# A change to a kernel

A Trainium2 kernel in Tile. Each change is traced through the code before it is run; then its result is given, and at the end why.

## The inputs

From the reference program:

~~~python
D_MODEL = 1024
BATCH = 1
SEQ = 2048
DEPTH = 1
D_PLE = 256
A_HEADS = 4
A_DK = 128
A_DV = 128
A_WIDTH = A_HEADS * A_DK
B_HEADS = 8
B_DH = 64
B_WIDTH = B_HEADS * B_DH
D_MIX = A_WIDTH + B_WIDTH
IN_WIDTHS = (A_WIDTH, A_WIDTH, A_HEADS * A_DV, A_HEADS * A_DV,
             B_WIDTH, B_WIDTH, B_WIDTH, B_WIDTH)
D_IN = sum(IN_WIDTHS)
CHUNK = 64
Q_BLOCK = 128
EPS = 1e-6
kernel_name = "hymba_hgrn2_stickbreaking_trunk"
_first_inputs = setup_inputs
_narrow_inputs = setup_inputs
_drawn_inputs = setup_inputs
def setup_inputs(seed: int = 0) -> dict:
    key = jax.random.key(seed)
    ks = jax.random.split(key, 14)
    f32 = jnp.float32
    nrm = lambda k, shape, s: jax.random.normal(k, shape, f32) * s
    return {
        "x": nrm(ks[0], (BATCH, SEQ, D_MODEL), 1.0),
        "p": nrm(ks[1], (DEPTH, BATCH, SEQ, D_PLE), 1.0),
        "norm_mix": 1.0 + nrm(ks[2], (DEPTH, D_MODEL), 0.02),
        "w_in": nrm(ks[3], (DEPTH, D_MODEL, D_IN), D_MODEL ** -0.5),
        "a_out_norm": 1.0 + nrm(ks[4], (DEPTH, A_HEADS * A_DV), 0.02),
        "b_out_norm": 1.0 + nrm(ks[5], (DEPTH, B_WIDTH), 0.02),
        "w_out": nrm(ks[6], (DEPTH, D_MIX, D_MODEL), 0.5 * D_MIX ** -0.5),
        "lb_logits": nrm(ks[7], (DEPTH, A_WIDTH), 0.1),
        "ple_gate_norm": 1.0 + nrm(ks[8], (DEPTH, D_MODEL), 0.02),
        "w_ple_gate": nrm(ks[9], (DEPTH, D_MODEL, D_MODEL), D_MODEL ** -0.5),
        "w_ple_proj": nrm(ks[10], (DEPTH, D_PLE, D_MODEL), D_PLE ** -0.5),
        "ple_post_norm": 1.0 + nrm(ks[11], (DEPTH, D_MODEL), 0.02),
        "final_norm": 1.0 + nrm(ks[12], (D_MODEL,), 0.02),
    }
def setup_inputs(seed=0):
    import zlib
    import numpy as np
    out = dict(_first_inputs(seed))
    spreads = {}
    factors = {}
    for name, (base, spread) in spreads.items():
        noise = np.random.default_rng([zlib.crc32(name.encode()), seed]).standard_normal(out[name].shape)
        drawn = base * np.exp(spread * noise) if base else spread * noise
        out[name] = __import__('jax').numpy.asarray(drawn.astype(out[name].dtype))
    for name, factor in factors.items():
        out[name] = (out[name] * factor).astype(out[name].dtype)
    return out
def setup_inputs(seed=0):
    out = dict(_narrow_inputs(seed))
    wider = {'norm_mix': 7.94,
     'a_out_norm': 12.0,
     'b_out_norm': 12.0,
     'ple_gate_norm': 12.0,
     'ple_post_norm': 6.91,
     'final_norm': 3.25}
    for name, times in wider.items():
        mean = out[name].mean()
        out[name] = (mean + times * (out[name] - mean)).astype(out[name].dtype)
    return out
def setup_inputs(seed=0):
    import zlib
    import numpy as np
    out = dict(_drawn_inputs(seed))
    spreads = {}
    factors = {}
    for name, (base, spread) in spreads.items():
        noise = np.random.default_rng([zlib.crc32(name.encode()), seed]).standard_normal(out[name].shape)
        drawn = base * np.exp(spread * noise) if base else spread * noise
        out[name] = __import__('jax').numpy.asarray(drawn.astype(out[name].dtype))
    for name, factor in factors.items():
        out[name] = (out[name] * factor).astype(out[name].dtype)
    return out
~~~

## The kernel

This version passes the check below. Parts that the changes do not touch are left out, as marked.

~~~python
from contextlib import ExitStack
import concourse.bass as bass
import concourse.tile as tile
from concourse import mybir
from concourse.masks import make_identity
from concourse._compat import with_exitstack
F32 = mybir.dt.float32
F16 = mybir.dt.float16
I32 = mybir.dt.int32
AF = mybir.ActivationFunctionType
ALU = mybir.AluOpType
PSUM = bass.MemoryType.PSUM
DRAM = bass.MemoryType.DRAM
P = 128
D = 1024
KD = D // P
CH = 512
EPS = 1e-6
NLEV = 7
WIN = 3
SX, SW, SY, SQ, SK, SV, SKB, SQF, SS, SA, SH, SP = 6, 4, 1, 1, 1, 2, 8, 2, 0, 10, 0, 1
def p2(e):
    return float(2.0 ** e)
# ... lines 24 to 30 left out
):
    nc = tc.nc
    S = x_nat.shape[0]
    NB = S // P
    NC = S // CH
    CB = CH // P
    W1 = WIN * P + 1
    AX = mybir.AxisListType.X
    cst = ctx.enter_context(tc.tile_pool(name="cst", bufs=1))
    xpool = ctx.enter_context(tc.tile_pool(name="xpool", bufs=1))
    wpool = ctx.enter_context(tc.tile_pool(name="wpool", bufs=2))
    kv = ctx.enter_context(tc.tile_pool(name="kv", bufs=1))
    wk = ctx.enter_context(tc.tile_pool(name="wk", bufs=1))
    dram = ctx.enter_context(tc.tile_pool(name="dram", bufs=1, space=DRAM))
    ps_pj = ctx.enter_context(tc.tile_pool(name="ps_pj", bufs=2, space=PSUM))
    ps_a = ctx.enter_context(tc.tile_pool(name="ps_a", bufs=4, space=PSUM))
    ps_o = ctx.enter_context(tc.tile_pool(name="ps_o", bufs=1, space=PSUM))
    ps_t = ctx.enter_context(tc.tile_pool(name="ps_t", bufs=1, space=PSUM))
    def b2(name, shape=(P, CH), dt=F32):
        return wk.tile(list(shape), dt, name=name, tag="b2", bufs=12)
    def e3(name, shape):
        return wk.tile(list(shape), F32, name=name, tag="e3", bufs=6)
    def s1(name, shape=(P, CH)):
        return wk.tile(list(shape), F16, name=name, tag="s1", bufs=22)
    def raw(name, shape=(P, CH)):
        return wk.tile(list(shape), F32, name=name, tag="raw", bufs=6)
    def pa(name, shape=(P, CH)):
        return ps_a.tile(list(shape), F32, name=name, tag="a")
    def split(hi, lo, src, scale):
        nc.scalar.activation(hi, src, AF.Copy, scale=scale)
        nc.vector.scalar_tensor_tensor(lo, src, scale, hi, op0=ALU.mult, op1=ALU.subtract)
    def rsqrt(ss, n, scale, eps, post=1.0):
        v = wk.tile([P, n], F32, name="rs_v", tag=f"rs_v{n}", bufs=2)
        y = wk.tile([P, n], F32, name="rs_y", tag=f"rs_y{n}", bufs=4)
        t = wk.tile([P, n], F32, name="rs_t", tag=f"rs_t{n}", bufs=2)
        nc.vector.tensor_scalar(v, ss, scale, eps, op0=ALU.mult, op1=ALU.add)
        nc.vector.tensor_scalar(t.bitcast(I32), v.bitcast(I32), 1, None, op0=ALU.arith_shift_right)
        nc.vector.tensor_scalar(y.bitcast(I32), t.bitcast(I32), -1, 0x5F3759DF, op0=ALU.mult, op1=ALU.add)
        for it in range(3):
            nc.vector.tensor_tensor(t, y, y, op=ALU.mult)
            nc.vector.scalar_tensor_tensor(t, t, -0.5, v, op0=ALU.mult, op1=ALU.mult)
            nc.vector.scalar_tensor_tensor(y, t, 1.5, y, op0=ALU.add, op1=ALU.mult)
        if post != 1.0:
            nc.vector.tensor_scalar(y, y, post, None, op0=ALU.mult)
        return y
    def small(name, n, bufs=4):
        return wk.tile([P, n], F32, name=name, tag=name, bufs=bufs)
    ident = cst.tile([P, P], F32, name="ident")
    make_identity(nc, ident)
    ones = cst.tile([P, P], F32, name="ones")
    nc.gpsimd.memset(ones, p2(SX))
    gm = cst.tile([P, KD], F32, name="gm")
    gy = cst.tile([P, KD], F32, name="gy")
    gg = cst.tile([P, KD], F32, name="gg")
# ... lines 85 to 87 left out
    lb = cst.tile([P, 4], F32, name="lb")
    nc.scalar.dma_start(lb, lb_l)
    oml = cst.tile([P, 4], F32, name="oml")
    flag = cst.tile([P, 2], F32, name="flag")
    nc.gpsimd.memset(flag, 0.0)
    dt_ = lambda name, shape, dt=F16: dram.tile(shape, dt, name=name)
# ... lines 94 to 98 left out
    class Weights:
        def __init__(self, src, gain, pool, tags):
            self.src, self.gain = src, gain
            self.h = pool.tile([P, KD, CH], F16, name="wh", tag=tags[0])
            self.l = pool.tile([P, KD, CH], F16, name="wl", tag=tags[1])
            self.r = {}
        def load(self, k):
            self.r[k] = raw("wr")
            nc.sync.dma_start(self.r[k], self.src[:, k, :])
        def split(self, k):
            g = self.gain[:, k : k + 1]
            nc.scalar.activation(self.h[:, k, :], self.r[k], AF.Copy, scale=g)
            nc.vector.scalar_tensor_tensor(self.l[:, k, :], self.r[k], g, self.h[:, k, :], op0=ALU.mult, op1=ALU.subtract)
        def prepare(self, ks):
            for k in ks:
                self.load(k)
                self.split(k)
# ... lines 116 to 120 left out
    def w_new(n):
        if n < 9:
            ws[n] = Weights(w_in[n], gm, wpool, ("wh", "wl")) if n < 8 else Weights(w_out[0], gy, wpool, ("wh", "wl"))
        else:
            src, gain = {9: (w_out[1], gy), 10: (w_gate[0], gg), 11: (w_gate[1], gg)}[n]
            c = NC - 1 - (n - 9)
            tags = (f"xh{c}", f"xl{c}") if c >= 1 else (f"xe{n}h", f"xe{n}l")
            ws[n] = Weights(src, gain, xpool, tags)
    clock = [0.0]
    def mm(out_, lhsT, rhs, start, stop):
        nc.tensor.matmul(out_, lhsT, rhs, start=start, stop=stop)
        clock[0] += rhs.free_size() / 2400.0 + 0.003
    def mm3(out_, pairs):
        for n, (x_, y_) in enumerate(pairs):
            mm(out_, x_, y_, n == 0, n == len(pairs) - 1)
    def tr(out_, in_):
        nc.tensor.transpose(out_, in_, ident)
        clock[0] += 0.109
    class Task:
        def __init__(self, gen, after=0.0):
            self.gen, self.ready = gen, clock[0] + after
    tasks = []
    def spawn(gen, after=0.0):
        tasks.append(Task(gen, after))
    def step_tasks():
        for t in tasks:
            if t.ready <= clock[0]:
                try:
                    t.ready = clock[0] + next(t.gen)
                    t.ready = max(t.ready, clock[0])
                except StopIteration:
                    tasks.remove(t)
                return True
        return False
    def run(stream):
        for _ in stream:
            while step_tasks():
                pass
    def drain():
        while tasks:
            if not step_tasks():
                clock[0] = min(t.ready for t in tasks)
    xh, xl = {}, {}
    def prep_x(c, extra=None):
        ss = small("ssx", CB, 2)
        hs_ = small("ssx2", 2 * CB, 2)
        xt = {}
        def load_t(k):
            if k < KD:
                xt[k] = raw("xt")
                nc.sync.dma_start(xt[k], x_t[c, :, k, :])
        for b in range(CB):
            for hf in range(2):
                xn = raw("xn")
                nc.sync.dma_start(xn, x_nat[c * CH + b * P : c * CH + (b + 1) * P, hf * CH : (hf + 1) * CH])
                junk = s1("junk")
                nc.scalar.activation(junk, xn, AF.Square, accum_out=hs_[:, 2 * b + hf : 2 * b + hf + 1])
            yield 0.5
        load_t(0)
        load_t(1)
        nc.vector.tensor_reduce(ss, hs_.rearrange("p (b h) -> p b h", h=2), axis=AX, op=ALU.add)
        r = rsqrt(ss, CB, 1.0 / D, EPS)
        dgs = []
        for b in range(CB):
            dg = wk.tile([P, P], F32, name="dg", tag="dg", bufs=2)
            nc.vector.tensor_scalar(dg, ident, r[:, b : b + 1], None, op0=ALU.mult)
            if b == 0:
                yield 3.0
                bc = pa("bc")
            nc.tensor.matmul(bc[:, b * P : (b + 1) * P], ones, dg, start=True, stop=True)
        bcs = b2("bcs")
        nc.scalar.copy(bcs, bc)
        xh[c] = xpool.tile([P, KD, CH], F16, name="xh", tag=f"xh{c}")
        xl[c] = xpool.tile([P, KD, CH], F16, name="xl", tag=f"xl{c}")
        for k in range(KD):
            load_t(k + 2)
            if extra is not None:
                extra(k)
            xs = b2("xs")
            nc.vector.tensor_tensor(xs, xt[k], bcs, op=ALU.mult)
            nc.scalar.copy(xh[c][:, k, :], xs)
            (nc.gpsimd if k % 2 else nc.vector).tensor_tensor(xl[c][:, k, :], xs, xh[c][:, k, :], op=ALU.subtract)
            yield 1.2
    w_new(0)
    for _ in prep_x(NC - 1, lambda k: ws[0].prepare([k])):
        pass
    sm = cst.tile([P, 4], F32, name="sm")
    tot = cst.tile([P, 4], F32, name="tot")
# ... lines 209 to 214 left out
    masks = cst.tile([P, NLEV, 64], F32, name="masks")
    nc.gpsimd.memset(masks, 1.0)
    for lv in range(NLEV):
        B = 1 << lv
# ... lines 219 to 223 left out
    reset = cst.tile([P, 2, W1], F32, name="reset")
# ... lines 225 to 227 left out
    UN = p2(-SX - SW)
    def passes(w, c):
        for k in range(KD):
            for a, b in ((w.h, xh[c]), (w.h, xl[c]), (w.l, xh[c])):
                yield k, a, b
    def proj_t(w, c, cols, res):
        pss = [ps_pj.tile([P, CH], F32, name="pj", tag="pj") for _ in cols]
        for n, (k, a, b) in enumerate(passes(w, c)):
            for ps, col in zip(pss, cols):
                mm(ps, a[:, k, col : col + P], b[:, k, :], n == 0, n == 3 * KD - 1)
            if n % 3 == 2:
                yield
        res.extend(pss)
    def proj_n(w, c, half, res):
        ps = ps_pj.tile([P, 2, 256], F32, name="pj", tag="pj")
        for i in range(2):
            b0 = (half * 2 + i) * P
            for n, (k, a, b) in enumerate(passes(w, c)):
                mm(ps[:, i, :], b[:, k, b0 : b0 + P], a[:, k, 256:512], n == 0, n == 3 * KD - 1)
                if n % 6 == 5:
                    yield
        res.append(ps)
    def y_out(y, eg, c):
        tp = ps_t.tile([P, CH], F32, name="tp", tag="t")
        for b in range(CB):
            tr(tp[:, b * P : (b + 1) * P], y[:, b, :])
        yh, yl = s1("yh"), s1("yl")
        split(yh, yl, tp, p2(SY))
        nc.sync.dma_start(yh_d[c, :, eg, :], yh)
        nc.sync.dma_start(yl_d[c, :, eg, :], yl)
    def gate_silu(gs, ps, half):
        sg = wk.tile([P, 2, P], F32, name="sg", tag="sg", bufs=2)
        nc.scalar.activation(sg, ps[:, :, P:256], AF.Sigmoid, scale=UN)
        nc.vector.scalar_tensor_tensor(gs[:, 2 * half : 2 * half + 2, :], ps[:, :, P:256], UN, sg, op0=ALU.mult, op1=ALU.mult)
    pending = {}
    kvt = {}
    def two_tiles(u, w, c, use):
        if u == 0:
            res = []
            yield from proj_t(w, c, [0, P], res)
            for i in range(2):
                use(i, res[i])
        else:
            for i in range(2):
                res = []
                yield from proj_t(w, c, [i * P], res)
                use(i, res[0])
    def proj_A(u, g, h, c):
        w = ws[g]
        k_, f_, q_ = b2("k_"), b2("f_"), b2("q_")
        def use(i, ps):
            if i == 0:
                nc.scalar.activation(k_, ps, AF.Sigmoid, scale=-UN)
                nc.vector.tensor_scalar(k_, k_, oml[:, h : h + 1], None, op0=ALU.mult)
                nc.vector.tensor_scalar(f_, k_, -1.0, 1.0, op0=ALU.mult, op1=ALU.add)
            else:
                sq = b2("sq")
                nc.scalar.activation(sq, ps, AF.Sigmoid, scale=UN)
                nc.vector.scalar_tensor_tensor(q_, ps, UN, sq, op0=ALU.mult, op1=ALU.mult)
        yield from two_tiles(u, w, c, use)
        vh, vl = s1("vh", (P, CB, P)), s1("vl", (P, CB, P))
        gs = b2("gs", (P, CB, P))
        for half in range(2):
            res = []
            yield from proj_n(w, c, half, res)
            s2 = slice(2 * half, 2 * half + 2)
            split(vh[:, s2, :], vl[:, s2, :], res[0][:, :, 0:P], UN * p2(SV))
            gate_silu(gs, res[0], half)
        spawn(mix_A(h, c, k_, f_, q_, vh, vl, gs))
    def proj_B(u, g, pr, c):
        w = ws[g]
        if c == NC - 1:
            t = [kv.tile([P, KD * CH], F16, name="bkv", tag=f"bkv{i}") for i in range(2)]
            kvt["k"] = [a[:, 0:S] for a in t]
            kvt["v"] = [a[:, S : 2 * S].rearrange("p (b d) -> p b d", d=P) for a in t]
        kt = dict(kvt)
        cs = slice(c * CH, (c + 1) * CH)
        qh, ql = s1("bqh"), s1("bql")
        def use(i, ps):
            if i == 0:
                split(qh, ql, ps, UN * p2(SQ))
            else:
                split(kt["k"][0][:, cs], kt["k"][1][:, cs], ps, UN * p2(SK))
        yield from two_tiles(u, w, c, use)
        gs = b2("gs", (P, CB, P))
        for half in range(2):
            res = []
            yield from proj_n(w, c, half, res)
            s2 = slice(c * CB + 2 * half, c * CB + 2 * half + 2)
            split(kt["v"][0][:, s2, :], kt["v"][1][:, s2, :], res[0][:, :, 0:P], UN * p2(SV))
            gate_silu(gs, res[0], half)
        nc.sync.dma_start(qh_d[pr, :, cs], qh)
        nc.sync.dma_start(ql_d[pr, :, cs], ql)
        nc.sync.dma_start(gs_d[pr, :, cs], gs.rearrange("p b d -> p (b d)"))
        if c == 0:
# ... lines 323 to 325 left out
            nc.sync.dma_start(vl_d[pr], kt["v"][1])
        spawn(mix_B(pr, c, qh, ql, kt, gs))
    state = {}
    def mix_A(h, c, k_, f_, q_, vh, vl, gs):
        sc = b2("sc", (P, CB, P))
        nc.gpsimd.memset(sc, 0.0)
        kp = [(s1("kp"), s1("kp")) for i in range(2)]
        for t in kp[0]:
            nc.gpsimd.memset(t, 0.0)
        qh, ql = s1("qh"), s1("ql")
        split(qh, ql, q_, p2(SQF))
        split(kp[1][0], kp[1][1], k_, p2(SKB))
        nc.gpsimd.tensor_tensor(q_, q_, f_, op=ALU.mult)
        v4 = lambda t, B: t.rearrange("p (n h b) -> p n h b", h=2, b=B)
        q3 = lambda t, B: t.rearrange("p (n b) -> p n b", b=B)
        T = {0: f_}
        qc = {}
        def parts(lv):
            B = 1 << lv
            qc[lv] = s1("qch", (P, CH // 2)), s1("qcl", (P, CH // 2))
            split(q3(qc[lv][0], B), q3(qc[lv][1], B), v4(q_, B)[:, :, 0, :], p2(SQF))
            if lv > 0:
                kh, kl = kp[(lv + 1) % 2]
                split(v4(kh, B)[:, :, 1, :], v4(kl, B)[:, :, 1, :], v4(k_, B)[:, :, 1, :], p2(SKB))
        def update(lv):
            B = 1 << lv
            nb = CH // (2 * B)
            T2 = T[lv].rearrange("p (n h) -> p n h", h=2)
            bcast = lambda i: T2[:, :, i : i + 1].broadcast_to([P, nb, B])
            nc.vector.tensor_tensor(v4(q_, B)[:, :, 0, :], v4(q_, B)[:, :, 0, :], bcast(1), op=ALU.mult)
            nc.gpsimd.tensor_tensor(v4(k_, B)[:, :, 1, :], v4(k_, B)[:, :, 1, :], bcast(0), op=ALU.mult)
            T[lv + 1] = wk.tile([P, nb], F32, name="Tn", tag=f"T{lv}")
            nc.vector.tensor_tensor(T[lv + 1], T2[:, :, 0], T2[:, :, 1], op=ALU.mult)
# ... lines 359 to 368 left out
        for lv in range(NLEV):
            B = 1 << lv
# ... lines 371 to 383 left out
            else:
                for b in range(CB):
                    nc.vector.copy_predicated(dst[:, b], q3(msk, B), q3(lps[:, b], B))
            if lv + 1 < NLEV:
                parts(lv + 1)
                update(lv + 1)
            yield 1.8
        qh, ql = s1("qh"), s1("ql")
        split(qh, ql, q_, p2(SQF))
        sch, scl = s1("sch", (P, CB, P)), s1("scl", (P, CB, P))
        split(sch, scl, sc, p2(SS - SQF - SKB))
        kt = pa("kt", (P, CB, P))
        for b in range(CB):
            tr(kt[:, b, :], k_[:, b * P : (b + 1) * P])
        kth, ktl = s1("kth", (P, CB, P)), s1("ktl", (P, CB, P))
        split(kth, ktl, kt, p2(SKB))
        yield 1.8
        sp = ps_t.tile([P, CB, P], F32, name="sp", tag="t")
        for b in reversed(range(CB)):
            mm3(sp[:, b, :], [(kth[:, b, :], vh[:, b, :]), (kth[:, b, :], vl[:, b, :]), (ktl[:, b, :], vh[:, b, :])])
        op = ps_o.tile([P, CB, P], F32, name="op", tag="o")
        first = c == NC - 1
        if first:
            state[h] = wk.tile([P, P], F32, name="st_")
        st_ = state[h]
        ss = small("ssA", CB)
        for b in reversed(range(CB)):
# ... lines 411 to 415 left out
            else:
                sh = wk.tile([P, P], F16, name="sh", bufs=2)
                sl = wk.tile([P, P], F16, name="sl", bufs=2)
                split(sh, sl, st_, p2(SS - SQF - SKB))
                pairs += [(qh[:, r_], sh), (qh[:, r_], sl), (ql[:, r_], sh)]
                nc.vector.scalar_tensor_tensor(st_, st_, T[NLEV][:, b : b + 1], sp[:, b, :], op0=ALU.mult, op1=ALU.add)
                yield 1.2
            mm3(op[:, b, :], pairs)
            junk = s1("junkA", (P, P))
            nc.scalar.activation(junk, op[:, b, :], AF.Square, accum_out=ss[:, b : b + 1])
        r = rsqrt(ss, CB, 1.0 / P, EPS * p2(2 * (SS + SV)))
        y = b2("y", (P, CB, P))
        for b in range(CB):
            nc.vector.scalar_tensor_tensor(y[:, b, :], op[:, b, :], r[:, b : b + 1], gs[:, b, :], op0=ALU.mult, op1=ALU.mult)
        yield 5.0
        y_out(y, h, c)
        done(h, c)
    ZS = p2(-SQ - SK) / 8.0
    def mix_B(pr, c, qh, ql, kt, gs):
        op = ps_o.tile([P, CB, 2, 64], F32, name="op", tag="o")
        left = [CB]
        def block(b):
            bg = c * CB + b
            n_ = min(WIN, NB - bg)
            w_ = n_ * P
            win = slice(bg * P, bg * P + w_)
            s1_ = slice(b * P, (b + 1) * P)
            kh, kl = kt["k"]
            sg, f = e3("sgB", (P, 2, WIN * P)), e3("fB", (P, 2, W1))
            nc.gpsimd.memset(f[:, :, 0:1], 0.0)
            for hd in range(2):
                rr = slice(64 * hd, 64 * hd + 64)
                z = pa("z")
                mm3(z[:, :w_], [(a[rr, s1_], bb[rr, win]) for a, bb in ((qh, kh), (qh, kl), (ql, kh))])
                nc.scalar.activation(f[:, hd, 1 : 1 + w_], z[:, :w_], AF.Sigmoid, scale=-ZS)
                nc.scalar.activation(sg[:, hd, :w_], z[:, :w_], AF.Sigmoid, scale=ZS)
            pr_ = e3("prB", (P, 2, W1))
            if n_ == WIN:
                fl = lambda t: t.rearrange("p h w -> p (h w)")
                nc.vector.tensor_tensor_scan(fl(pr_), fl(f), fl(reset), 0.0, op0=ALU.mult, op1=ALU.max)
            else:
                for hd in range(2):
                    nc.vector.tensor_tensor_scan(
                        pr_[:, hd, : w_ + 1], f[:, hd, : w_ + 1], reset[:, hd, : w_ + 1], 0.0, op0=ALU.mult, op1=ALU.max)
            nc.gpsimd.tensor_tensor(sg[:, :, :w_], sg[:, :, :w_], pr_[:, :, :w_], op=ALU.mult)
            if bg + WIN < NB:
                nc.gpsimd.tensor_tensor(flag, flag, pr_[:, :, WIN * P], op=ALU.add)
            yield 5.5
            ats = []
            for hd in range(2):
                at = pa("at", (P, WIN, P))
                for j in range(n_):
                    tr(at[:, j, :], sg[:, hd, j * P : (j + 1) * P])
                ath, atl = s1("ath", (P, WIN, P)), s1("atl", (P, WIN, P))
                split(ath[:, :n_, :], atl[:, :n_, :], at[:, :n_, :], p2(SA))
                ats.append((ath, atl))
            yield 2.0
            for hd, (ath, atl) in enumerate(ats):
                pairs = []
                for j in range(n_):
                    vh, vl = (t[:, bg + j, 64 * hd : 64 * hd + 64] for t in kt["v"])
                    pairs += [(ath[:, j, :], vh), (ath[:, j, :], vl), (atl[:, j, :], vh)]
                mm3(op[:, b, hd, :], pairs)
            left[0] -= 1
            if left[0] == 0:
                spawn(finish())
        def finish():
            sqt = b2("sqt", (P, CB * 2, 64))
            op8 = op.rearrange("p b h d -> p (b h) d")
            nc.scalar.activation(sqt, op8, AF.Square)
            ss = small("ssB", CB * 2)
            nc.vector.tensor_reduce(ss, sqt, axis=AX, op=ALU.add)
            r = rsqrt(ss, CB * 2, 1.0 / 64, EPS * p2(2 * (SA + SV)))
            gr = b2("gr", (P, CB * 2, 64))
            nc.gpsimd.tensor_tensor(gr, gs.rearrange("p b (h d) -> p (b h) d", h=2), r.unsqueeze(2).broadcast_to([P, CB * 2, 64]), op=ALU.mult)
            y = b2("y", (P, CB, P))
            nc.vector.tensor_tensor(y.rearrange("p b (h d) -> p (b h) d", h=2), op8, gr, op=ALU.mult)
            yield 7.0
            y_out(y, 4 + pr, c)
            done(4 + pr, c)
# ... lines 496 to 501 left out
    def done(eg, c):
        if eg != groups[7][1] + (4 if groups[7][0] == "B" else 0):
            return
        n = NC - 1 - c
        pool, tags = ((kv, ("bkv0", "bkv1")), (xpool, ("xh0", "xl0")))[n % 2]
        if n < 2:
            yt[c] = [pool.tile([P, KD, CH], F16, name="fy", tag=t) for t in tags]
        else:
            yt[c] = yt[c + 2]
    def nat_proj(pool, tag, lh, ll, nk, w, res):
        for half in range(2):
            ps = pool.tile([P, CH], F32, name="np", tag=tag)
            n = 0
            for k in range(nk):
                wh_, wl_ = w(half, k)
                for a, bb in ((lh(k), wh_), (lh(k), wl_), (ll(k), wh_)):
                    mm(ps, a, bb, n == 0, n == 3 * nk - 1)
                    n += 1
                yield
            res.append(ps)
    def row_rsqrt(srcs, scale, eps, post=1.0):
        s2, s_ = small("ss2", 2), small("ss1", 1)
        for half in range(2):
            junk = s1("junk")
            nc.scalar.activation(junk, srcs[half], AF.Square, accum_out=s2[:, half : half + 1])
        nc.vector.tensor_tensor(s_, s2[:, 0:1], s2[:, 1:2], op=ALU.add)
        return rsqrt(s_, 1, scale, eps, post)
    def final_out(st, yh, yl, ph, pl, rows):
        xn = []
        for half in range(2):
            xn.append(raw("xn_f"))
            nc.sync.dma_start(xn[half], x_nat[rows, hss[half]])
        ops_ = []
        yield from nat_proj(ps_pj, "pj", yh, yl, KD, lambda half, k: (ws[8 + half].h[:, k, :], ws[8 + half].l[:, k, :]), ops_)
        h = st["h"] = []
        for half in range(2):
            h.append(b2("h_f"))
            nc.vector.scalar_tensor_tensor(h[half], ops_[half], p2(-SY - SW), xn[half], op0=ALU.mult, op1=ALU.add)
        st["rg"] = row_rsqrt(h, 1.0 / D, EPS, post=p2(-SH - SW))
        pps = []
        yield from nat_proj(ps_a, "a", ph, pl, 2, lambda half, k: (wph[:, k, hss[half]], wpl[:, k, hss[half]]), pps)
        rp = row_rsqrt(pps, 1.0 / D, EPS * p2(2 * (SP + SW)))
        st["pe"] = []
        for half in range(2):
            st["pe"].append(e3("pe", (P, CH)))
            nc.vector.scalar_tensor_tensor(st["pe"][half], pps[half], rp, gpost[:, hss[half]], op0=ALU.mult, op1=ALU.mult)
    def final_tr(st):
        ht = st["ht"] = []
        for half in range(2):
            tp = pa("htp", (P, 4, P))
            for j in range(4):
                tr(tp[:, j, :], st["h"][half][:, j * P : (j + 1) * P])
            ht.append((s1("hth", (P, 4, P)), s1("htl", (P, 4, P))))
            split(ht[half][0], ht[half][1], tp, p2(SH))
    def final_gate(st, rows):
        ht, h, pe = st["ht"], st["h"], st["pe"]
        gps = []
        yield from nat_proj(ps_a, "a", lambda k: ht[k // 4][0][:, k % 4, :], lambda k: ht[k // 4][1][:, k % 4, :], KD,
                            lambda half, k: (ws[10 + half].h[:, k, :], ws[10 + half].l[:, k, :]), gps)
        for half in range(2):
            gt = e3("gt", (P, CH))
            nc.scalar.activation(gt, gps[half], AF.Sigmoid, scale=st["rg"])
            nc.gpsimd.tensor_tensor(pe[half], gt, pe[half], op=ALU.mult)
            nc.vector.tensor_tensor(h[half], h[half], pe[half], op=ALU.add)
        rf = row_rsqrt(h, 1.0 / D, EPS)
        for half in range(2):
            ot = b2("ot")
            nc.vector.scalar_tensor_tensor(ot, h[half], rf, gfin[:, hss[half]], op0=ALU.mult, op1=ALU.mult)
            nc.sync.dma_start(out[rows, hss[half]], ot)
    def p_parts(src, w):
        parts = []
        for k in range(2):
            ptr, hi, lo = raw("ptr", (P, w)), s1("ph", (P, w)), s1("pl", (P, w))
            nc.sync.dma_start(ptr, src(k))
            split(hi, lo, ptr, p2(SP))
            parts.append((hi, lo))
        return parts
    def prepare_task(n):
        w = ws[n]
        w.load(0)
        w.load(1)
        for k in range(KD):
            if k + 2 < KD:
                w.load(k + 2)
            w.split(k)
            yield 2.0
    late = {}
    def late_weights():
        gw = wpool.tile([P, 2, D], F32, name="gw", tag="wh")
        nc.sync.dma_start(gw[:, 0, :], g_post.broadcast_to([P, D]))
        nc.sync.dma_start(gw[:, 1, :], g_fin.broadcast_to([P, D]))
        wp = wpool.tile([P, 2, 2, D], F16, name="wp", tag="wl")
        for k in range(2):
            for hf in range(2):
                hs = slice(hf * CH, (hf + 1) * CH)
                wpr = raw("wpr")
                nc.sync.dma_start(wpr, w_ple[:, k, hs])
                split(wp[:, 0, k, hs], wp[:, 1, k, hs], wpr, p2(SW))
        return gw[:, 0, :], gw[:, 1, :], wp[:, 0], wp[:, 1]
    def weight_piece(n, ks):
        for k in ks:
            ws[n].load(k)
            yield 2.5
            ws[n].split(k)
    for u, (g, c) in enumerate(order):
# ... lines 607 to 609 left out
        if g == 0 and c > 0:
            spawn(prep_x(c - 1), 0.0)
        spawn(weight_piece(g + 1, range(KD * i0 // NC, KD * (i0 + 1) // NC)), 3.0)
        kind, i = groups[g]
        run((proj_A if kind == "A" else proj_B)(u, g, i, c))
        if g == 7 and i0 < 3 and c > 0:
            w_new(9 + i0)
            spawn(prepare_task(9 + i0), 0.5)
    for n in range(9, 12):
        if n not in ws:
            w_new(n)
            for _ in prepare_task(n):
                pass
    gpost, gfin, wph, wpl = late_weights()
    prev = None
    for c in reversed(range(NC)):
        while c not in yt:
            if not step_tasks():
                clock[0] = min(t.ready for t in tasks)
        yh, yl = yt[c]
        nc.sync.dma_start(yh, yh_d[c])
        nc.sync.dma_start(yl, yl_d[c])
        pp = p_parts(lambda k: p_t[c, :, k, :], CH)
# ... lines 633 to 643 left out
    run(final_gate(*prev))
    def final_block(yh, yl, ph, pl, rows):
        st = {}
        for _ in final_out(st, yh, yl, ph, pl, rows):
            pass
        final_tr(st)
        for _ in final_gate(st, rows):
            pass
    ind = small("ind", 2, 1)
    nc.vector.tensor_scalar(ind, flag, 0.0, None, op0=ALU.is_gt)
    fps = ps_t.tile([1, 2], F32, name="fps", tag="t")
# ... lines 655 to 657 left out
    fint = wk.tile([1, 1], I32, name="fint")
    nc.vector.tensor_scalar(fint, fsum[0:1], 0.0, None, op0=ALU.is_gt)
    far = nc.values_load(fint[0:1, 0:1], min_val=0, max_val=1)
    def full_rows(rs, gkv, gyt, cc, bb):
        r0 = cc * CH + bb * P
        rows = bass.ds(r0, P)
        yh, yl = gyt[:, :, 0:P], gyt[:, :, P : 2 * P]
        part = lambda t, ks: t[bass.ds(cc, 1), :, ks, bass.ds(bb * P, P)].rearrange("o p k t -> (o p) k t")
        nc.sync.dma_start(yh[:, 0:4, :], part(yh_d, slice(0, 4)))
        nc.sync.dma_start(yl[:, 0:4, :], part(yl_d, slice(0, 4)))
        nc.vector.memset(rs, 0.0)
        nc.vector.tensor_copy(rs[:, rows], ident)
        for pr in range(4):
            q = [s1("gq", (P, P)) for i in range(2)]
            kk = [t[:, 0:S] for t in gkv]
            vv = [t[:, S : 2 * S].rearrange("p (b c) -> p b c", c=P) for t in gkv]
            gsb = b2("ggs", (P, P))
            for t, src in zip(q, (qh_d, ql_d)):
                nc.sync.dma_start(t, src[pr, :, rows])
            for t, src in zip(kk + vv, (kh_d, kl_d, vh_d, vl_d)):
                nc.sync.dma_start(t, src[pr])
            nc.sync.dma_start(gsb, gs_d[pr, :, rows])
            op = ps_o.tile([P, 2, 64], F32, name="gop", tag="o")
            for hd in range(2):
                rr = slice(64 * hd, 64 * hd + 64)
                carry = None
                for m in range(NC):
                    ms = slice(m * CH, (m + 1) * CH)
                    z = pa("gz")
                    for n, (a, b2_) in enumerate(((q[0], kk[0]), (q[0], kk[1]), (q[1], kk[0]))):
                        nc.tensor.matmul(z, a[rr, :], b2_[rr, ms], start=n == 0, stop=n == 2)
                    f, sg = b2("gf"), b2("gsg")
                    nc.scalar.activation(f, z, AF.Sigmoid, scale=-ZS)
                    nc.scalar.activation(sg, z, AF.Sigmoid, scale=ZS)
                    new = e3("gpr", (P, CH + 1))
                    if m == 0:
                        nc.vector.memset(new[:, 0:1], 0.0)
                    else:
                        nc.vector.tensor_copy(new[:, 0:1], carry[:, CH : CH + 1])
                    carry = new
                    nc.vector.tensor_tensor_scan(carry[:, 1:], f, rs[:, ms], carry[:, 0:1], op0=ALU.mult, op1=ALU.max)
                    nc.vector.tensor_tensor(sg, sg, carry[:, 0:CH], op=ALU.mult)
                    at = pa("gat", (P, CB, P))
                    for j in range(CB):
                        nc.tensor.transpose(at[:, j, :], sg[:, j * P : (j + 1) * P], ident)
                    ath, atl = s1("gath", (P, CB, P)), s1("gatl", (P, CB, P))
                    split(ath, atl, at, p2(SA))
                    for j in range(CB):
                        s_ = m * CB + j
                        vs = [v[:, s_, rr] for v in vv]
                        for n, (a, b2_) in enumerate(((ath, vs[0]), (ath, vs[1]), (atl, vs[0]))):
                            nc.tensor.matmul(op[:, hd, :], a[:, j, :], b2_, start=s_ == 0 and n == 0, stop=s_ == NB - 1 and n == 2)
            sq_ = b2("gsq", (P, 2, 64))
            nc.scalar.activation(sq_, op, AF.Square)
            ss = small("gss", 2, 1)
            nc.vector.tensor_reduce(ss, sq_, axis=AX, op=ALU.add)
            r = rsqrt(ss, 2, 1.0 / 64, EPS * p2(2 * (SA + SV)))
            y = b2("gy_", (P, 2, 64))
            for hd in range(2):
                nc.vector.scalar_tensor_tensor(y[:, hd, :], op[:, hd, :], r[:, hd : hd + 1], gsb[:, 64 * hd : 64 * hd + 64],
                                               op0=ALU.mult, op1=ALU.mult)
            tp = ps_t.tile([P, P], F32, name="gtp", tag="t")
            nc.tensor.transpose(tp, y.rearrange("p h d -> p (h d)"), ident)
            split(yh[:, 4 + pr, :], yl[:, 4 + pr, :], tp, p2(SY))
        pp = p_parts(lambda k: p_t[bass.ds(cc, 1), :, k, bass.ds(bb * P, P)].rearrange("o p t -> (o p) t"), P)
        final_block(lambda k: yh[:, k, :], lambda k: yl[:, k, :], lambda k: pp[k][0], lambda k: pp[k][1], rows)
    with tc.If(far > 0):
        rs = xpool.tile([P, S], F32, name="rs", tag="xl0")
        gyt = xpool.tile([P, KD, CH], F16, name="gyt", tag="xh0")
        gkv = [kv.tile([P, KD * CH], F16, name="gkv", tag=f"bkv{i}") for i in range(2)]
# ... lines 728 to 730 left out
def lay_out(x, p, norm_mix, w_in, a_out_norm, b_out_norm, w_out, lb_logits,
# ... lines 732 to 734 left out
    S = x.shape[1]
# ... lines 736 to 742 left out
    gr = []
# ... lines 744 to 755 left out
def kernel(**inputs):
# ... lines 757 to 761 left out
    args = [nc.dram_tensor(n, a.shape, mybir.dt.from_np(a.dtype), kind="ExternalInput").ap() for n, a in arrays.items()]
    S = arrays["x_nat"].shape[0]
    args.append(nc.dram_tensor("out", (S, D), F32, kind="ExternalOutput").ap())
# ... lines 765 to 769 left out
~~~

## The check

Each version is built for the chip and then run in the instruction-level simulator with its race detector on. The run must end, and the outputs must be finite and agree with the reference within bounds. A version can fail by a data race, a semaphore race, a deadlock, NaN or inf, wrong values, a read of memory that it has not written, or a refusal by the build. The simulator fills memory that was never written with NaN and refuses most reads of bytes that still belong to an earlier tile. Tile gives a tile its slot at its first write; tiles of one tag take their slots in the order in which the code first writes them, while other ready work may be reordered; a deadlock over slots is found when the kernel is built.

## Change 1, to the kernel above

~~~diff
--- before.py
+++ after.py
@@ -46,14 +46,14 @@
     ps_a = ctx.enter_context(tc.tile_pool(name="ps_a", bufs=4, space=PSUM))
     ps_o = ctx.enter_context(tc.tile_pool(name="ps_o", bufs=1, space=PSUM))
     ps_t = ctx.enter_context(tc.tile_pool(name="ps_t", bufs=1, space=PSUM))
-    def b2(name, shape=(P, CH), dt=F32):
-        return wk.tile(list(shape), dt, name=name, tag="b2", bufs=12)
-    def e3(name, shape):
-        return wk.tile(list(shape), F32, name=name, tag="e3", bufs=6)
-    def s1(name, shape=(P, CH)):
-        return wk.tile(list(shape), F16, name=name, tag="s1", bufs=22)
+    BUFS = dict(e0=2, e1=2, e2=2, gs=3, sq=1, sc=2, y=2, kp0=1, kp1=1, kp2=1, kp3=1, qh=2, ql=2, qch=3, qcl=3,
+                vh=2, vl=2, sch=1, scl=1, kth=1, ktl=1, yh=2, yl=2, ath=3, atl=3, raw=6)
+    def f32(tag, shape=(P, CH)):
+        return wk.tile(list(shape), F32, name=tag + "_t", tag=tag, bufs=BUFS[tag])
+    def f16(tag, shape=(P, CH)):
+        return wk.tile(list(shape), F16, name=tag + "_t", tag=tag, bufs=BUFS[tag])
     def raw(name, shape=(P, CH)):
-        return wk.tile(list(shape), F32, name=name, tag="raw", bufs=6)
+        return f32("raw", shape)
     def pa(name, shape=(P, CH)):
         return ps_a.tile(list(shape), F32, name=name, tag="a")
     def split(hi, lo, src, scale):
@@ -154,8 +154,7 @@
         return False
     def run(stream):
         for _ in stream:
-            while step_tasks():
-                pass
+            pass
     def drain():
         while tasks:
             if not step_tasks():
@@ -173,7 +172,7 @@
             for hf in range(2):
                 xn = raw("xn")
                 nc.sync.dma_start(xn, x_nat[c * CH + b * P : c * CH + (b + 1) * P, hf * CH : (hf + 1) * CH])
-                junk = s1("junk")
+                junk = f16("yh")
                 nc.scalar.activation(junk, xn, AF.Square, accum_out=hs_[:, 2 * b + hf : 2 * b + hf + 1])
             yield 0.5
         load_t(0)
@@ -188,7 +187,7 @@
                 yield 3.0
                 bc = pa("bc")
             nc.tensor.matmul(bc[:, b * P : (b + 1) * P], ones, dg, start=True, stop=True)
-        bcs = b2("bcs")
+        bcs = f32("sc")
         nc.scalar.copy(bcs, bc)
         xh[c] = xpool.tile([P, KD, CH], F16, name="xh", tag=f"xh{c}")
         xl[c] = xpool.tile([P, KD, CH], F16, name="xl", tag=f"xl{c}")
@@ -196,7 +195,7 @@
             load_t(k + 2)
             if extra is not None:
                 extra(k)
-            xs = b2("xs")
+            xs = f32("y")
             nc.vector.tensor_tensor(xs, xt[k], bcs, op=ALU.mult)
             nc.scalar.copy(xh[c][:, k, :], xs)
             (nc.gpsimd if k % 2 else nc.vector).tensor_tensor(xl[c][:, k, :], xs, xh[c][:, k, :], op=ALU.subtract)
@@ -251,7 +250,7 @@
         tp = ps_t.tile([P, CH], F32, name="tp", tag="t")
         for b in range(CB):
             tr(tp[:, b * P : (b + 1) * P], y[:, b, :])
-        yh, yl = s1("yh"), s1("yl")
+        yh, yl = f16("yh"), f16("yl")
         split(yh, yl, tp, p2(SY))
         nc.sync.dma_start(yh_d[c, :, eg, :], yh)
         nc.sync.dma_start(yl_d[c, :, eg, :], yl)
@@ -274,19 +273,19 @@
                 use(i, res[0])
     def proj_A(u, g, h, c):
         w = ws[g]
-        k_, f_, q_ = b2("k_"), b2("f_"), b2("q_")
+        k_, f_, q_ = f32("e0"), f32("e1"), f32("e2")
         def use(i, ps):
             if i == 0:
                 nc.scalar.activation(k_, ps, AF.Sigmoid, scale=-UN)
                 nc.vector.tensor_scalar(k_, k_, oml[:, h : h + 1], None, op0=ALU.mult)
                 nc.vector.tensor_scalar(f_, k_, -1.0, 1.0, op0=ALU.mult, op1=ALU.add)
             else:
-                sq = b2("sq")
+                sq = f32("sq")
                 nc.scalar.activation(sq, ps, AF.Sigmoid, scale=UN)
                 nc.vector.scalar_tensor_tensor(q_, ps, UN, sq, op0=ALU.mult, op1=ALU.mult)
         yield from two_tiles(u, w, c, use)
-        vh, vl = s1("vh", (P, CB, P)), s1("vl", (P, CB, P))
-        gs = b2("gs", (P, CB, P))
+        vh, vl = f16("vh", (P, CB, P)), f16("vl", (P, CB, P))
+        gs = f32("gs", (P, CB, P))
         for half in range(2):
             res = []
             yield from proj_n(w, c, half, res)
@@ -302,14 +301,14 @@
             kvt["v"] = [a[:, S : 2 * S].rearrange("p (b d) -> p b d", d=P) for a in t]
         kt = dict(kvt)
         cs = slice(c * CH, (c + 1) * CH)
-        qh, ql = s1("bqh"), s1("bql")
+        qh, ql = f16("qh"), f16("ql")
         def use(i, ps):
             if i == 0:
                 split(qh, ql, ps, UN * p2(SQ))
             else:
                 split(kt["k"][0][:, cs], kt["k"][1][:, cs], ps, UN * p2(SK))
         yield from two_tiles(u, w, c, use)
-        gs = b2("gs", (P, CB, P))
+        gs = f32("gs", (P, CB, P))
         for half in range(2):
             res = []
             yield from proj_n(w, c, half, res)
@@ -327,12 +326,12 @@
         spawn(mix_B(pr, c, qh, ql, kt, gs))
     state = {}
     def mix_A(h, c, k_, f_, q_, vh, vl, gs):
-        sc = b2("sc", (P, CB, P))
+        sc = f32("sc", (P, CB, P))
         nc.gpsimd.memset(sc, 0.0)
-        kp = [(s1("kp"), s1("kp")) for i in range(2)]
+        kp = [(f16(f"kp{2 * i}"), f16(f"kp{2 * i + 1}")) for i in range(2)]
         for t in kp[0]:
             nc.gpsimd.memset(t, 0.0)
-        qh, ql = s1("qh"), s1("ql")
+        qh, ql = f16("qh"), f16("ql")
         split(qh, ql, q_, p2(SQF))
         split(kp[1][0], kp[1][1], k_, p2(SKB))
         nc.gpsimd.tensor_tensor(q_, q_, f_, op=ALU.mult)
@@ -342,7 +341,7 @@
         qc = {}
         def parts(lv):
             B = 1 << lv
-            qc[lv] = s1("qch", (P, CH // 2)), s1("qcl", (P, CH // 2))
+            qc[lv] = f16("qch", (P, CH // 2)), f16("qcl", (P, CH // 2))
             split(q3(qc[lv][0], B), q3(qc[lv][1], B), v4(q_, B)[:, :, 0, :], p2(SQF))
             if lv > 0:
                 kh, kl = kp[(lv + 1) % 2]
@@ -388,14 +387,14 @@
                 parts(lv + 1)
                 update(lv + 1)
             yield 1.8
-        qh, ql = s1("qh"), s1("ql")
+        qh, ql = f16("qh"), f16("ql")
         split(qh, ql, q_, p2(SQF))
-        sch, scl = s1("sch", (P, CB, P)), s1("scl", (P, CB, P))
+        sch, scl = f16("sch", (P, CB, P)), f16("scl", (P, CB, P))
         split(sch, scl, sc, p2(SS - SQF - SKB))
         kt = pa("kt", (P, CB, P))
         for b in range(CB):
             tr(kt[:, b, :], k_[:, b * P : (b + 1) * P])
-        kth, ktl = s1("kth", (P, CB, P)), s1("ktl", (P, CB, P))
+        kth, ktl = f16("kth", (P, CB, P)), f16("ktl", (P, CB, P))
         split(kth, ktl, kt, p2(SKB))
         yield 1.8
         sp = ps_t.tile([P, CB, P], F32, name="sp", tag="t")
@@ -421,10 +420,10 @@
                 nc.vector.scalar_tensor_tensor(st_, st_, T[NLEV][:, b : b + 1], sp[:, b, :], op0=ALU.mult, op1=ALU.add)
                 yield 1.2
             mm3(op[:, b, :], pairs)
-            junk = s1("junkA", (P, P))
+            junk = f16("qch", (P, P))
             nc.scalar.activation(junk, op[:, b, :], AF.Square, accum_out=ss[:, b : b + 1])
         r = rsqrt(ss, CB, 1.0 / P, EPS * p2(2 * (SS + SV)))
-        y = b2("y", (P, CB, P))
+        y = f32("y", (P, CB, P))
         for b in range(CB):
             nc.vector.scalar_tensor_tensor(y[:, b, :], op[:, b, :], r[:, b : b + 1], gs[:, b, :], op0=ALU.mult, op1=ALU.mult)
         yield 5.0
@@ -441,7 +440,7 @@
             win = slice(bg * P, bg * P + w_)
             s1_ = slice(b * P, (b + 1) * P)
             kh, kl = kt["k"]
-            sg, f = e3("sgB", (P, 2, WIN * P)), e3("fB", (P, 2, W1))
+            sg, f = f32("e0", (P, 2, WIN * P)), f32("e1", (P, 2, W1))
             nc.gpsimd.memset(f[:, :, 0:1], 0.0)
             for hd in range(2):
                 rr = slice(64 * hd, 64 * hd + 64)
@@ -449,7 +448,7 @@
                 mm3(z[:, :w_], [(a[rr, s1_], bb[rr, win]) for a, bb in ((qh, kh), (qh, kl), (ql, kh))])
                 nc.scalar.activation(f[:, hd, 1 : 1 + w_], z[:, :w_], AF.Sigmoid, scale=-ZS)
                 nc.scalar.activation(sg[:, hd, :w_], z[:, :w_], AF.Sigmoid, scale=ZS)
-            pr_ = e3("prB", (P, 2, W1))
+            pr_ = f32("e2", (P, 2, W1))
             if n_ == WIN:
                 fl = lambda t: t.rearrange("p h w -> p (h w)")
                 nc.vector.tensor_tensor_scan(fl(pr_), fl(f), fl(reset), 0.0, op0=ALU.mult, op1=ALU.max)
@@ -466,7 +465,7 @@
                 at = pa("at", (P, WIN, P))
                 for j in range(n_):
                     tr(at[:, j, :], sg[:, hd, j * P : (j + 1) * P])
-                ath, atl = s1("ath", (P, WIN, P)), s1("atl", (P, WIN, P))
+                ath, atl = f16("ath", (P, WIN, P)), f16("atl", (P, WIN, P))
                 split(ath[:, :n_, :], atl[:, :n_, :], at[:, :n_, :], p2(SA))
                 ats.append((ath, atl))
             yield 2.0
@@ -480,15 +479,15 @@
             if left[0] == 0:
                 spawn(finish())
         def finish():
-            sqt = b2("sqt", (P, CB * 2, 64))
+            sqt = f32("sc", (P, CB * 2, 64))
             op8 = op.rearrange("p b h d -> p (b h) d")
             nc.scalar.activation(sqt, op8, AF.Square)
             ss = small("ssB", CB * 2)
             nc.vector.tensor_reduce(ss, sqt, axis=AX, op=ALU.add)
             r = rsqrt(ss, CB * 2, 1.0 / 64, EPS * p2(2 * (SA + SV)))
-            gr = b2("gr", (P, CB * 2, 64))
+            gr = f32("sq", (P, CB * 2, 64))
             nc.gpsimd.tensor_tensor(gr, gs.rearrange("p b (h d) -> p (b h) d", h=2), r.unsqueeze(2).broadcast_to([P, CB * 2, 64]), op=ALU.mult)
-            y = b2("y", (P, CB, P))
+            y = f32("y", (P, CB, P))
             nc.vector.tensor_tensor(y.rearrange("p b (h d) -> p (b h) d", h=2), op8, gr, op=ALU.mult)
             yield 7.0
             y_out(y, 4 + pr, c)
@@ -522,7 +521,7 @@
     def row_rsqrt(srcs, scale, eps, post=1.0):
         s2, s_ = small("ss2", 2), small("ss1", 1)
         for half in range(2):
-            junk = s1("junk")
+            junk = f16("yh")
             nc.scalar.activation(junk, srcs[half], AF.Square, accum_out=s2[:, half : half + 1])
         nc.vector.tensor_tensor(s_, s2[:, 0:1], s2[:, 1:2], op=ALU.add)
         return rsqrt(s_, 1, scale, eps, post)
@@ -535,7 +534,7 @@
         yield from nat_proj(ps_pj, "pj", yh, yl, KD, lambda half, k: (ws[8 + half].h[:, k, :], ws[8 + half].l[:, k, :]), ops_)
         h = st["h"] = []
         for half in range(2):
-            h.append(b2("h_f"))
+            h.append(f32(f"e{half}"))
             nc.vector.scalar_tensor_tensor(h[half], ops_[half], p2(-SY - SW), xn[half], op0=ALU.mult, op1=ALU.add)
         st["rg"] = row_rsqrt(h, 1.0 / D, EPS, post=p2(-SH - SW))
         pps = []
@@ -543,7 +542,7 @@
         rp = row_rsqrt(pps, 1.0 / D, EPS * p2(2 * (SP + SW)))
         st["pe"] = []
         for half in range(2):
-            st["pe"].append(e3("pe", (P, CH)))
+            st["pe"].append(f32(("e2", "gs")[half]))
             nc.vector.scalar_tensor_tensor(st["pe"][half], pps[half], rp, gpost[:, hss[half]], op0=ALU.mult, op1=ALU.mult)
     def final_tr(st):
         ht = st["ht"] = []
@@ -551,7 +550,7 @@
             tp = pa("htp", (P, 4, P))
             for j in range(4):
                 tr(tp[:, j, :], st["h"][half][:, j * P : (j + 1) * P])
-            ht.append((s1("hth", (P, 4, P)), s1("htl", (P, 4, P))))
+            ht.append((f16(("qh", "vh")[half], (P, 4, P)), f16(("ql", "vl")[half], (P, 4, P))))
             split(ht[half][0], ht[half][1], tp, p2(SH))
     def final_gate(st, rows):
         ht, h, pe = st["ht"], st["h"], st["pe"]
@@ -559,19 +558,19 @@
         yield from nat_proj(ps_a, "a", lambda k: ht[k // 4][0][:, k % 4, :], lambda k: ht[k // 4][1][:, k % 4, :], KD,
                             lambda half, k: (ws[10 + half].h[:, k, :], ws[10 + half].l[:, k, :]), gps)
         for half in range(2):
-            gt = e3("gt", (P, CH))
+            gt = f32("sc")
             nc.scalar.activation(gt, gps[half], AF.Sigmoid, scale=st["rg"])
             nc.gpsimd.tensor_tensor(pe[half], gt, pe[half], op=ALU.mult)
             nc.vector.tensor_tensor(h[half], h[half], pe[half], op=ALU.add)
         rf = row_rsqrt(h, 1.0 / D, EPS)
         for half in range(2):
-            ot = b2("ot")
+            ot = f32("y")
             nc.vector.scalar_tensor_tensor(ot, h[half], rf, gfin[:, hss[half]], op0=ALU.mult, op1=ALU.mult)
             nc.sync.dma_start(out[rows, hss[half]], ot)
     def p_parts(src, w):
         parts = []
         for k in range(2):
-            ptr, hi, lo = raw("ptr", (P, w)), s1("ph", (P, w)), s1("pl", (P, w))
+            ptr, hi, lo = raw("ptr", (P, w)), f16(("sch", "kth")[k], (P, w)), f16(("scl", "ktl")[k], (P, w))
             nc.sync.dma_start(ptr, src(k))
             split(hi, lo, ptr, p2(SP))
             parts.append((hi, lo))
@@ -610,6 +609,7 @@
         if g == 0 and c > 0:
             spawn(prep_x(c - 1), 0.0)
         spawn(weight_piece(g + 1, range(KD * i0 // NC, KD * (i0 + 1) // NC)), 3.0)
+        drain()
         kind, i = groups[g]
         run((proj_A if kind == "A" else proj_B)(u, g, i, c))
         if g == 7 and i0 < 3 and c > 0:
@@ -620,6 +620,7 @@
             w_new(n)
             for _ in prepare_task(n):
                 pass
+    drain()
     gpost, gfin, wph, wpl = late_weights()
     prev = None
     for c in reversed(range(NC)):
@@ -668,10 +669,10 @@
         nc.vector.memset(rs, 0.0)
         nc.vector.tensor_copy(rs[:, rows], ident)
         for pr in range(4):
-            q = [s1("gq", (P, P)) for i in range(2)]
+            q = [f16(t, (P, P)) for t in ("vh", "vl")]
             kk = [t[:, 0:S] for t in gkv]
             vv = [t[:, S : 2 * S].rearrange("p (b c) -> p b c", c=P) for t in gkv]
-            gsb = b2("ggs", (P, P))
+            gsb = f32("gs", (P, P))
             for t, src in zip(q, (qh_d, ql_d)):
                 nc.sync.dma_start(t, src[pr, :, rows])
             for t, src in zip(kk + vv, (kh_d, kl_d, vh_d, vl_d)):
@@ -686,10 +687,10 @@
                     z = pa("gz")
                     for n, (a, b2_) in enumerate(((q[0], kk[0]), (q[0], kk[1]), (q[1], kk[0]))):
                         nc.tensor.matmul(z, a[rr, :], b2_[rr, ms], start=n == 0, stop=n == 2)
-                    f, sg = b2("gf"), b2("gsg")
+                    f, sg = f32("e0"), f32("e1")
                     nc.scalar.activation(f, z, AF.Sigmoid, scale=-ZS)
                     nc.scalar.activation(sg, z, AF.Sigmoid, scale=ZS)
-                    new = e3("gpr", (P, CH + 1))
+                    new = f32("e2", (P, CH + 1))
                     if m == 0:
                         nc.vector.memset(new[:, 0:1], 0.0)
                     else:
@@ -700,19 +701,19 @@
                     at = pa("gat", (P, CB, P))
                     for j in range(CB):
                         nc.tensor.transpose(at[:, j, :], sg[:, j * P : (j + 1) * P], ident)
-                    ath, atl = s1("gath", (P, CB, P)), s1("gatl", (P, CB, P))
+                    ath, atl = f16("kp0", (P, CB, P)), f16("kp1", (P, CB, P))
                     split(ath, atl, at, p2(SA))
                     for j in range(CB):
                         s_ = m * CB + j
                         vs = [v[:, s_, rr] for v in vv]
                         for n, (a, b2_) in enumerate(((ath, vs[0]), (ath, vs[1]), (atl, vs[0]))):
                             nc.tensor.matmul(op[:, hd, :], a[:, j, :], b2_, start=s_ == 0 and n == 0, stop=s_ == NB - 1 and n == 2)
-            sq_ = b2("gsq", (P, 2, 64))
+            sq_ = f32("sc", (P, 2, 64))
             nc.scalar.activation(sq_, op, AF.Square)
             ss = small("gss", 2, 1)
             nc.vector.tensor_reduce(ss, sq_, axis=AX, op=ALU.add)
             r = rsqrt(ss, 2, 1.0 / 64, EPS * p2(2 * (SA + SV)))
-            y = b2("gy_", (P, 2, 64))
+            y = f32("y", (P, 2, 64))
             for hd in range(2):
                 nc.vector.scalar_tensor_tensor(y[:, hd, :], op[:, hd, :], r[:, hd : hd + 1], gsb[:, 64 * hd : 64 * hd + 64],
                                                op0=ALU.mult, op1=ALU.mult)
~~~

### Trace

1. The diff, hunk by hunk.
 - Helpers: tags `b2` (12 slots), `e3` (6) and `s1` (22) go. `BUFS` gives each role its own tag. `raw` keeps 6 slots.
 - `run`: no longer steps tasks. `drain()` is added before each unit and before `late_weights()`.
 - `prep_x`: junk takes `yh`, `bcs` takes `sc`, `xs` takes `y`.
 - `y_out`, `proj_A`, `proj_B`: `yh/yl`, `e0/e1/e2`, `sq`, `vh/vl`, `gs`, `qh/ql`.
 - `mix_A`: `sc`, `kp0..kp3` (1 each), `qh/ql`, `qch/qcl`, `sch/scl/kth/ktl` (1 each), junk on `qch`, `y`.
 - `mix_B`: `sg/f/pr_` on `e0/e1/e2` (2 each), `ath/atl` (3), `finish` on `sc`, `sq`, `y`.
 - Final part: `h` on `e0/e1`, `pe` on `e2/gs`, `ht` on `qh/ql` and `vh/vl`, `gt` on `sc`, `ot` on `y`, `p_parts` on `sch/scl/kth/ktl`.
 - `full_rows`: `vh/vl`, `gs`, `e0/e1/e2`, `kp0/kp1`, `sc`, `y`.

2. Space per partition. Before: 12·2048 + 6·3080 + 22·1024 + 12288 = 77872 bytes. After, fp32: e0 2·3072, e1 and e2 4·3080, gs 3·2048, sq 2048, sc and y 4·2048, raw 12288, which make 47136. The fp16 tags hold 32 slots; qch and qcl need only 512 bytes each and ath/atl 768, so the sum is 32768 − 3072 − 1536 = 28160. The total 75296 is below the old one. PSUM pools are untouched: 2+4+1+1 = 8 banks.

3. Names. Does every key exist in `BUFS`? Computed keys are `f"kp{2 * i}"` giving kp0 and kp2, `f"kp{2 * i + 1}"` giving kp1 and kp3, `f"e{half}"` giving e0 and e1, and the pairs `("e2","gs")`, `("qh","vh")`, `("ql","vl")`, `("sch","kth")`, `("scl","ktl")`, `("vh","vl")`. All are listed. Other wk tags on the page (such as `dg`, `sg`, `sh`, `sl`, `T{lv}`, `rs_*`) do not clash. Every printed `b2(`, `e3(` and `s1(` is replaced; `b2_` and `s1_` are local variables.

4. The schedule. Unit 0: `ws[0]` was prepared before the loop. `weight_piece` is spawned and, with c = 3, `prep_x(2)` as well if the first unit is (0, 3); `drain()` finishes both, then the projection runs alone and spawns its mix. A middle unit drains the previous mix, its blocks and `finish`, the weight piece and any `prep_x`, then projects. Can `drain` spin? When nothing is ready it sets `clock[0] = min(t.ready ...)`, so one task becomes ready each time. At most one mix is therefore in flight. The last mix is drained before `late_weights()`. The loop `while c not in yt` then finds its keys, because each `done` has run.

5. The weights for the next group. Are they written before the first read? `weight_piece(g + 1, ...)` is drained before the unit that spawned it, so all pieces of group g+1 precede that group's units, provided the left-out loop lines give w_new and i0 the meaning their uses show. `prep_x(c - 1)` is drained before projection c, so `xh[c - 1]` exists earlier than before. For `w_new(9 + i0)`, `prepare_task` overwrites `xh{c}` after `run` has issued the last projection on that c, and Tile orders that reuse.

6. `sc`, 2 slots, and `y`, 2. `mix_A` holds one `sc` through the seven levels, and `prep_x` one `bcs` through the eight k trips. At most two live, two slots. `xs` dies within its trip after the copy and subtract; `y` dies at the four transposes of `y_out`. `finish` takes `sqt` after no `mix_A` is alive. Nothing here waits on a tile that waits back.

7. The single-slot tags. `kp0..kp3` are allocated once per `mix_A` and rewritten in place by `parts`, as before. The next mix's memset needs the former mix's matmuls, already issued in full. `sq` serves `proj_A` and `gr`, never together. `sch/scl/kth/ktl` are taken once per mix; in the final part `p_parts` gives k = 0 to one pair and k = 1 to the other, so one call needs one slot of each. `raw`: `prepare_task` holds at most 3, `weight_piece` 1; `prep_x` holds about 3 beside a weight piece. Six suffice.

8. `qh/ql`, 2 slots. `mix_A` writes a first pair, then rebinds to a second after the levels, so two at most. `proj_B` holds one through `mix_B`. `qch/qcl`, 3: `parts(lv + 1)` is called while lv is in use, two live; junk follows after the levels. The body of the level loop is partly left out, so its reads of these names cannot be seen.

9. `mix_B`, the tightest place. `sg` lives from its sigmoids to the transposes after `yield 5.5`; `e0` has 2 slots, whereas the old shared `e3` could hold up to four `sg` with f and pr_ of the current block. What happens with three blocks begun? `sg2` waits for `sg0`; z20 and z21 hold two of the four `a` banks; at00 and at01 get the other two, `sg0` is transposed and freed, and the chain moves. With four begun before the first transposes, z20, z21, z30, z31 hold all four banks while their `sg` sigmoids wait for e0, and at00 cannot get a bank: a cycle. Which depth is real? The lines starting the blocks are left out. `mix_B` has no printed yield of its own but is driven by `next(t.gen)`, so a left-out line must yield. A stagger above 5.5/3 ≈ 1.84 keeps fewer than four begun. This stays an open risk, not a finding.

10. `f` and `pr_` in the same blocks. `f` is freed by the scan, `pr_` by the multiply and the flag add, all before the yield, so two slots never block. `ath/atl`: two per block, freed by the block's `mm3`. If a second block makes a fourth before that, its split waits on matmuls that depend only on tiles already filled. No cycle.

11. The final part. `h` takes one e0 and one e1 per row block, `pe` one e2 and one gs, `ht` one each of qh, ql, vh, vl. Only one `prev` is kept, as in `run(final_gate(*prev))`, so two row blocks live at once; the slots are 2, and gs has 3. The pipelining lines are left out. `gt` and `ot` are short. Within `final_out`, `row_rsqrt` junk on `yh` dies at its write.

12. `full_rows`. `carry` and `new` need 2 e2 slots: at m = 0 one; at m = 1 the copy reads the first; at m = 2 the first is free after the m = 1 copy and the m = 0 multiply. `kp0/kp1` with one slot: the split at m + 1 waits for matmuls of m, which wait for nothing later. `q` on vh/vl dies before `final_block` takes them for `ht`.

13. Engines and dtypes. Every replaced tile keeps fp32 or fp16 and its shape, so operands stay legal and values do not change. Removing task stepping moves emission order only; Tile derives the waits. In `mix_A`, `sp` and the later `tp` share the single `t` bank, and with one mix at a time there is no competing owner.

14. Weighing. No printed line yields a fault. The riskiest new access is the third block's `sg` write on `e0`; it closes with the `at = pa("at", ...)` banks still free at depth three, and only a depth of four would make a build deadlock. Second is a slot cycle in the left-out final pipelining, limited by the single `prev`. The forecast is a pass, with deadlock the likeliest alternative.

Verdict before the run: it passes the check (chance of passing: 80 in 100).

### Result

The version passed the check.

## Why change 1 passed

A near version deadlocked:

~~~text
DeadlockException: Deadlock detected!
Tile raw_t_15999 (needed by I-16002, InstDMACopy from kernel.py::574) is waiting for a slot of tag 'raw' of pool 'wk' (bufs=6); all of that tag's slots are held by raw_t_15322, raw_t_15324, raw_t_15547, raw_t_15549, raw_t_15772, raw_t_15774.
Tile e0_t_15376 (needed by I-15377, InstTensorScalarPtr from kernel.py::538) is waiting for a slot of tag 'e0' of pool 'wk' (bufs=2); all of that tag's slots are held by e0_t_14979, e0_t_15237.
Tile e1_t_15378 (needed by I-15379, InstTensorScalarPtr from kernel.py::538) is waiting for a slot of tag 'e1' of pool 'wk' (bufs=2); all of that tag's slots are held by e1_t_14980, e1_t_15239.
[cut]
~~~

From that version to this one:

~~~diff
--- before.py
+++ after.py
@@ -621,4 +621,5 @@
             for _ in prepare_task(n):
                 pass
+    drain()
     gpost, gfin, wph, wpl = late_weights()
     prev = None
~~~

The pass rests on the `drain()` before `late_weights()`. Change 1 empties `run`, so a mix spawned by the last unit waits until something steps it. In the final loop only `while c not in yt` is printed as doing so, and it skips a c already done.

The near version lacks that line. Its message fits exactly. `e0_t_14979` and `e1_t_14980` are made back to back, as `k_, f_` in `proj_A` are. Counting tiles and instructions from there through the rest of `proj_A` (170), `late_weights` (20), two loads and `p_parts` (12) gives 15183 for the first row block's first `xn_f`, and 54 more gives `e0_t_15237`, its first `h`. So `k_` keeps one of two e0 slots, the first row block's `h` the other, and `e0_t_15376`, the second row block's `h`, waits.

`k_` is freed only by `mix_A`. Its last reads of `k_`, the transposes into `kt`, need a slot of PSUM tag `a`, and the code writes the row blocks' `htp`, which needs `h`, on that tag first: this closes the `k_` side of the cycle, though the cut message does not show that part. The raw slots are full behind it, with the `xn_f` pairs of the second, third and fourth row blocks. The rule, from the settled tile order: first writes of one tag follow code order. Drained first, `k_` is gone and two `h` fit two slots.

On a chip. No chip run of this version is shown, and a pass in the simulator leaves that open.

The trace in hindsight. The forecast was right. Step 4 decides it: "The last mix is drained before `late_weights()`" frees e0 and e1, and step 11 counts two row blocks on two slots. The trace never joined the two, so the `drain()` that matters went unnamed as protection.

Step 14's ranking is not borne out in "The riskiest new access is the third block's `sg` write on `e0`": the near version broke at the second row block's `h` on `e0`, against a `k_` still held. The numbers of step 2 recount correctly: 47136, 28160, 75296. In step 9, 5.5/3 is 1.83, not 1.84.

Step 9 rests on left-out block starts; the pass settles that no slot deadlock arises there. Steps 5, 8 and 11 also rest partly on left-out lines.

To carry over. When shared tags become per-role tags and background tasks are no longer stepped, check at each phase change that every spawned task still holding a tile is drained before the next phase takes slots of the same tags.
